# A change to a kernel

A Trainium2 kernel in Tile for eight cores. Each change is traced through the code before it is run; then its result is given, and at the end why.

## The inputs

From the reference program:

~~~python
D_MODEL = 1024
BATCH = 1
SEQ = 512
DEPTH = 1
GRID_W = 64
CTX_LEN = 256
ATTN_HEADS = 8
ATTN_KV_HEADS = 2
ATTN_GROUP = ATTN_HEADS // ATTN_KV_HEADS
ATTN_HEAD_DIM = 64
WINDOW = 128
ATTN_BLOCK = 128
ROPE_BASE = 10000.0
DN_HEADS = 4
DN_HEAD_DIM = 128
DN_CONV = 5
DN_CHUNK = 64
ATTN_Q_W = ATTN_HEADS * ATTN_HEAD_DIM
ATTN_KV_W = ATTN_KV_HEADS * ATTN_HEAD_DIM
DN_W = DN_HEADS * DN_HEAD_DIM
MIX_W = ATTN_Q_W + DN_W
D_IN = ATTN_Q_W + 2 * ATTN_KV_W + 4 * DN_W + 4 * DN_HEADS
IN_SPLITS = (ATTN_Q_W, ATTN_Q_W + ATTN_KV_W, ATTN_Q_W + 2 * ATTN_KV_W,
             ATTN_Q_W + 2 * ATTN_KV_W + 3 * DN_W, ATTN_Q_W + 2 * ATTN_KV_W + 4 * DN_W)
PEER_HEADS = 8
PEER_N_KEYS = 128
PEER_EXPERTS = PEER_N_KEYS ** 2
PEER_KEY_HALF = 128
PEER_TOPK = 16
PEER_BLOCK = 128
DEEPNORM_ALPHA = (2 * DEPTH) ** 0.25
DEEPNORM_BETA = (8 * DEPTH) ** -0.25
LN_EPS = 1e-6
NEG_INF = -1e30
kernel_name = "hybrid_swa_gdn_peer_dit_layer"
_drawn_inputs = setup_float32
def setup_float32(seed: int = 0) -> dict:
    key = jax.random.key(0)
    ks = jax.random.split(key, 22)
    d = D_MODEL
    def nrm(k, shape, s):
        return jax.random.normal(k, shape, jnp.float32) * s
    dt = jnp.exp(jax.random.uniform(ks[9], (DEPTH, 2, DN_HEADS), jnp.float32,
                                    minval=math.log(1e-3), maxval=math.log(1e-1)))
    return {
        "x": nrm(ks[0], (BATCH, SEQ, d), 1.0),
        "c": nrm(ks[1], (BATCH, d), 1.0),
        "ctx": nrm(ks[2], (BATCH, CTX_LEN, d), 1.0),
        "c_ctx": nrm(ks[3], (d,), 1.0),
        "w_ada": nrm(ks[4], (DEPTH, d, 6 * d), d ** -0.5),
        "b_ada": nrm(ks[5], (DEPTH, 6 * d), 0.02),
        "w_in": nrm(ks[6], (DEPTH, d, D_IN), d ** -0.5),
        "conv_w": nrm(ks[7], (DEPTH, DN_CONV, 3 * DN_W), DN_CONV ** -0.5),
        "a_log": jnp.log(jax.random.uniform(ks[8], (DEPTH, 2, DN_HEADS), jnp.float32,
                                            minval=1.0, maxval=16.0)),
        "dt_bias": dt + jnp.log(-jnp.expm1(-dt)),
        "sink": nrm(ks[10], (DEPTH, ATTN_HEADS), 0.5),
        "dn_norm_w": 1.0 + nrm(ks[11], (DEPTH, DN_HEAD_DIM), 0.02),
        "w_out": nrm(ks[12], (DEPTH, MIX_W, d), MIX_W ** -0.5 * DEEPNORM_BETA),
        "ln1_g": 1.0 + nrm(ks[13], (DEPTH, d), 0.02),
        "ln1_b": nrm(ks[14], (DEPTH, d), 0.02),
        "peer_wq": nrm(ks[15], (DEPTH, d, PEER_HEADS * 2 * PEER_KEY_HALF), d ** -0.5),
        "peer_sub_keys": nrm(ks[16], (DEPTH, 2, PEER_N_KEYS, PEER_KEY_HALF), PEER_KEY_HALF ** -0.5),
        "peer_u": nrm(ks[17], (DEPTH, PEER_EXPERTS, d), d ** -0.5),
        "peer_v": nrm(ks[18], (DEPTH, PEER_EXPERTS, d), DEEPNORM_BETA),
        "ln2_g": 1.0 + nrm(ks[19], (DEPTH, d), 0.02),
        "ln2_b": nrm(ks[20], (DEPTH, d), 0.02),
    }
def setup_float32(seed=0):
    import zlib
    import numpy as np
    out = dict(_drawn_inputs(seed))
    spreads = {}
    factors = {'sink': 8.0, 'dn_norm_w': 4.209, 'ln2_g': 2.84, 'ln2_b': 2.949}
    for name, (base, spread) in spreads.items():
        noise = np.random.default_rng([zlib.crc32(name.encode()), seed]).standard_normal(out[name].shape)
        drawn = base * np.exp(spread * noise) if base else spread * noise
        out[name] = jnp.asarray(drawn.astype(out[name].dtype))
    for name, factor in factors.items():
        out[name] = (out[name] * factor).astype(out[name].dtype)
    return out
def setup_inputs():
    return {k: jnp.asarray(v).astype(jnp.bfloat16) for k, v in setup_float32(0).items()}
~~~

## The kernel

This version passes the check below. Parts that the changes do not touch are left out, as marked.

~~~python
import numpy as np
import concourse.bass as bass
from concourse import mybir
ACT = mybir.ActivationFunctionType
ALU = mybir.AluOpType
AX = mybir.AxisListType
F32 = mybir.dt.float32
BF = mybir.dt.bfloat16
FH = mybir.dt.float16
I32 = mybir.dt.int32
G8 = [list(range(8))]
ALPHA = 2.0 ** 0.25
EPS = 1e-6
NEG = -1e30
CAND = [(0, 1, 16), (1, 1, 8), (2, 1, 5), (3, 1, 4), (4, 1, 3), (5, 3, 2), (8, 8, 1)]
NC_ = sum(n * m for _, n, m in CAND)
def input_shard_spec():
    e8 = ("core_a", "core_b", "hbm")
    return {
        "peer_u": (None, e8, None),
        "peer_v": (None, e8, None),
        "peer_wq": (None, None, e8),
        "sink": (None, e8),
        "a_log": (None, "hbm", ("core_a", "core_b")),
        "dt_bias": (None, "hbm", ("core_a", "core_b")),
    }
def _tables():
# ... lines 28 to 37 left out
    for d in range(2):
        tok = n if d == 0 else 511 - n
        for m in range(128):
            f = m % 64
            pos = tok // 64 if f < 32 else tok % 64
            a = pos * fr[f % 16]
            rope[d, m, 0] = np.cos(a)
            rope[d, m, 1] = np.sin(a) * (-1.0 if f % 32 < 16 else 1.0)
    i = np.arange(128)
    same = (i[:, None] // 64) == (i[None, :] // 64)
# ... lines 48 to 67 left out
    for r in range(128):
        if r < 64:
            mh[r, 8, r] = 1
            mh[r, 9, r + 64] = 1
        else:
            mh[r, 10, r - 64] = 1
            mh[r, 11, r] = 1
# ... lines 75 to 81 left out
    for d in range(2):
        for r in range(49):
            vid[d, r, r] = 1
        for j in range(5):
            for s in range(3):
                jj = j if d == 0 else 4 - j
                vid[d, 49 + j * 3 + s, 49 + jj * 3 + s] = 1
    ii = np.zeros((128, 2 * 256), np.float64)
    ii[:, :256] = np.tile(np.arange(128), 2)[None]
# ... lines 91 to 93 left out
def kernel(tc, ins, outs):
    import ml_dtypes
    nc = tc.nc
    T = _tables()
    out = outs[0]
    V, S, P, PE, SY = nc.vector, nc.scalar, nc.gpsimd, nc.tensor, nc.sync
# ... lines 100 to 109 left out
    def coll(o, i, stream=None, **kw):
        red = "reduce" in kw
        with tc.collective(replica_groups=G8, shared_outs=[o], shared_ins=[i] if red else [], sems=1, stream=stream) as cc:
            (recv,) = cc.sems
            inc = cc.remote_dma_broadcast_einops(o, i, remote_sem=recv, **kw)
            cc.wait_inc(recv, inc, acquire=[o], acquire_for_writing=[i] if red else [])
    cp = tc.alloc_tile_pool(name="cp", bufs=1)
    fp = tc.alloc_tile_pool(name="fp", bufs=1)
    up = tc.alloc_tile_pool(name="up", bufs=5)
    e1 = tc.alloc_tile_pool(name="e1", bufs=1)
    ps = tc.alloc_tile_pool(name="ps", bufs=4, space=bass.MemoryType.PSUM)
    psu = tc.alloc_tile_pool(name="psu", bufs=1, space=bass.MemoryType.PSUM)
    psa = tc.alloc_tile_pool(name="psa", bufs=1, space=bass.MemoryType.PSUM)
    ps2 = tc.alloc_tile_pool(name="ps2", bufs=1, space=bass.MemoryType.PSUM)
    def bank(shape, dt=F32, name="bk"):
        return ps.tile(shape, dt, tag="bk", name=name)
    def abank(shape, dt=F32):
        return psa.tile(shape, dt, tag="ab", name="ab")
    ubt = psu.tile([128, 1024], BF, name="ub")
    def ubank(shape, dt=F32):
        v = ubt[:]
        if dt != BF:
            v = v.bitcast(dt)
        a, b = shape[1:]
        return v[:, 0:a * b].rearrange("p (a b) -> p a b", b=b)
    S.preload_act_table_set("natural_log_exp_and_others")
    vrows = fp.tile([64, 128], BF, name="vrows")
    crows = fp.tile([16, 128], BF, name="crows")
    SY.dma_start(out=crows[0:8, :], in_=ins["c"][0].rearrange("(a p) -> a p", p=128))
    SY.dma_start(out=crows[8:16, :], in_=ins["c_ctx"][:].rearrange("(a p) -> a p", p=128))
    vid = fp.tile([64, 64], BF, name="vid")
# ... lines 141 to 143 left out
        S.dma_start(out=vrows[16 + 8 * n:24 + 8 * n, :], in_=ins[nm][0].rearrange("(a p) -> a p", p=128))
    S.dma_start(out=vrows[48:49, :], in_=ins["dn_norm_w"][:])
    for s in range(3):
        S.dma_start(out=vrows[49 + s:64:3, :], in_=ins["conv_w"][0][:, bass.ds(head * 128 + 512 * s, 128)])
    badar = fp.tile([1, 6, 128], BF, name="badar")
    S.dma_start(out=badar[:], in_=ins["b_ada"][:].rearrange("o (g n) -> o g n", g=6)[:, :, bass.ds(pid * 128, 128)])
    wad = e1.tile([128, 2, 8, 128], BF, name="wad")
    wada_v = ins["w_ada"][0].rearrange("(kt p) (g n) -> p g kt n", p=128, g=6)
    def load_wad(g, e):
        e.dma_start(out=wad[:, g], in_=wada_v[:, g, :, bass.ds(pid * 128, 128)])
    pdir = cp.tile([128, 3, 128], FH, name="pdir")
    x_sb = e1.tile([128, 6, 1024], BF, name="x_sb")
# ... lines 156 to 162 left out
    mb = cp.tile([128, 6, 128], BF, name="mb")
    SY.dma_start(out=mb[:], in_=dr["mb"][:])
    mh = cp.tile([128, 13, 128], FH, name="mh")
    c32 = cp.tile([128, 5, 128], F32, name="c32")
    w_in = ins["w_in"][0].rearrange("(kt p) n -> p kt n", p=128)
    wg = fp.tile([128, 8, 3, 128], BF, name="wg")
    for s in (1, 2, 0):
        SY.dma_start(out=wg[:, :, s, :], in_=w_in[:, :, bass.ds(head * 128 + 768 + 512 * s, 128)])
    wt = fp.tile([128, 8, 146], BF, name="wt")
    S.dma_start(out=wt[:, :, 130:146], in_=w_in[:, :, 2816:2832])
    S.dma_start(out=wt[:, :, 0:64], in_=w_in[:, :, bass.ds(kvh * 64 + 640, 64)])
    S.dma_start(out=wt[:, :, 64:128], in_=w_in[:, :, bass.ds(pid * 64 + 2304, 64)])
    SY.dma_start(out=c32[:], in_=dr["c32"][:])
    SY.dma_start(out=mh[:], in_=dr["mh"][:])
    wA = fp.tile([128, 8, 128], BF, name="wA")
    S.dma_start(out=wA[:, :, 0:64], in_=w_in[:, :, bass.ds(pid * 64, 64)])
    S.dma_start(out=wA[:, :, 64:128], in_=w_in[:, :, bass.ds(kvh * 64 + 512, 64)])
    small = cp.tile([128, 3], BF, name="small")
    S.dma_start(out=small[:, 0:1], in_=ins["a_log"][0].to_broadcast([128, 1]))
    S.dma_start(out=small[:, 1:2], in_=ins["dt_bias"][0].to_broadcast([128, 1]))
    S.dma_start(out=small[:, 2:3], in_=ins["sink"][:].to_broadcast([128, 1]))
    rope = fp.tile([128, 2, 512], FH, name="rope")
    SY.dma_start(out=rope[:], in_=dr["rope"][bass.ds(dirv, 1)].rearrange("o a b c -> (o a) b c"))
    xown = fp.tile([64, 1024], BF, name="xown")
    SY.dma_start(out=xown[:], in_=ins["x"][0][bass.ds(pid * 64, 64), :])
    wad2 = []
    for g in (2, 4):
        wt_ = up.tile([128, 2, 8, 128], BF, tag="ur", name="wad2")
        for i in range(2):
            SY.dma_start(out=wt_[:, i], in_=wada_v[:, g + i, :, bass.ds(pid * 128, 128)])
            wad2.append(wt_[:, i])
    w_out = fp.tile([128, 8, 1024], BF, name="w_out")
    SY.dma_start(out=w_out[:], in_=ins["w_out"][0].rearrange("(f p) d -> p f d", p=128))
    wq = fp.tile([128, 8, 256], BF, name="wq")
    SY.dma_start(out=wq[:], in_=ins["peer_wq"][0].rearrange("(kt p) n -> p kt n", p=128))
    keys = fp.tile([128, 2, 128], BF, name="keys")
    SY.dma_start(out=keys[:], in_=ins["peer_sub_keys"][0].rearrange("x k d -> k x d"))
    ii = cp.tile([128, 512], I32, name="ii")
    SY.dma_start(out=ii[:], in_=dr["ii"][:])
    u_raw = []
    for q in range(8):
        ur = up.tile([128, 2, 1024], BF, tag="ur", name="ur")
        SY.dma_start(out=ur[:], in_=ins["peer_u"][0][q * 256:(q + 1) * 256, :].rearrange("(t p) d -> p t d", p=128))
        u_raw.append(ur)
    idb = mb[:, 0]
    oneb = mb[:, 1]
    idh = mh[:, 0]
    tri, blk, one32, id32 = c32[:, 0], c32[:, 1], c32[:, 2], c32[:, 3]
    cst = cp.tile([128, 4], F32, name="cst")
# ... lines 212 to 217 left out
    cv = fp.tile([128, 16], F32, name="cv")
    V.tensor_copy(out=cv[:], in_=vps0[:])
    sc_e = fp.tile([128, 16], F32, name="sc_e")
# ... lines 221 to 223 left out
    scv = fp.tile([128, 16], FH, name="scv")
    V.tensor_mul(scv[:], sc_e[:], cv[:])
    scv2 = scv[:].rearrange("p (c k) -> p k c", c=2)
    one_r = fp.tile([1, 2], BF, name="one_r")
    V.memset(one_r[:], 1.0)
    def ada(gs, name):
        ap_ = bank([128, 8, 2])
        for n, g in enumerate(gs):
            PE.matmul(ap_[:, n, :], lhsT=badar[:, g, :], rhs=one_r[:], start=True, stop=False)
            for k in range(8):
                PE.matmul(ap_[:, n, :], lhsT=wad[:, g, k, :] if g < 2 else wad2[g - 2][:, k, :], rhs=scv2[:, k, :], start=False, stop=(k == 7))
        a = fp.tile([128, len(gs), 2], F32, name="ada" + name)
        V.tensor_copy(out=a[:], in_=ap_[:, 0:len(gs), :])
        return a
    a1 = ada([0, 1], "1")
    V.tensor_scalar_add(a1[:, 1, :], a1[:, 1, :], 1.0)
    ag1 = cp.tile([128, 8, 4], F32, name="ag1")
    coll(ag1[:], a1[:].rearrange("p g c -> p (g c)"), repeat="R p f -> S p R f")
    st = fp.tile([128, 6, 2, 6], F32, name="st")
    mv = fp.tile([128, 6, 2], F32, name="mv")
    rs = fp.tile([128, 6], F32, name="rs")
    xh = e1.tile([128, 6, 1024], FH, name="xh")
# ... lines 246 to 255 left out
    hT = fp.tile([128, 8, 768], FH, name="hT")
    for dt in range(8):
        pt = bank([128, 768], FH)
        for t in range(6):
            PE.transpose(pt[:, t * 128:(t + 1) * 128], xh[:, t, dt * 128:(dt + 1) * 128], pdir[:, 0])
        V.tensor_scalar(hT[:, dt, 0:512], pt[:, 0:512], ag1[:, dt, 2:3], ag1[:, dt, 0:1], op0=ALU.mult, op1=ALU.add)
        S.activation(hT[:, dt, 512:768], pt[:, 512:768], ACT.Identity, bias=ag1[:, dt, 1:2], scale=ag1[:, dt, 3:4])
    vps = bank([128, 64], BF)
    PE.transpose(vps[:], vrows[:], vid[:])
    vec = cp.tile([128, 64], F32, name="vec")
    V.tensor_copy(out=vec[:], in_=vps[:])
    V.tensor_copy(out=wt[:, :, 128:129], in_=wt[:, :, bass.ds(pid // 2 + dirv * 4 + 130, 1)])
    V.tensor_copy(out=wt[:, :, 129:130], in_=wt[:, :, bass.ds(pid // 2 + dirv * 4 + 138, 1)])
    wB = fp.tile([128, 8, 128], BF, name="wB")
# ... lines 270 to 273 left out
    dg = fp.tile([128, 15, 128], BF, name="dg")
    for j in range(15):
        P.tensor_scalar(dg[:, j, :], idb, vec[:, 49 + j:50 + j], None, op0=ALU.mult)
    cin = fp.tile([128, 3, 776], FH, name="cin", tag="big1")
    for lo, hi in ((0, 2), (514, 518), (774, 776)):
        P.memset(cin[:, :, lo:hi], 0.0)
    tokp = fp.tile([128, 6, 130], F32, name="tokp")
    act3 = fp.tile([128, 3, 768], FH, name="act3")
    def mm8(o, l, r):
        for k in range(8):
            PE.matmul(o, lhsT=l(k), rhs=r(k), start=(k == 0), stop=(k == 7))
# ... lines 285 to 287 left out
        V.tensor_copy(out=tokp[:, t], in_=tp[:])
    ET = mybir.EngineType
    act_order = tc.manual_schedule(engines={ET.Activation})
    act_order.__enter__()
    gt_ = fp.tile([128, 9, 6], F32, name="gt_")
    braw, araw = tokp[:, :, 128], tokp[:, :, 129]
    lnb, spa, beta, gg, nab, gam, bexp, kfac, egl = (gt_[:, i] for i in range(9))
    V.tensor_scalar_add(spa, araw, small[:, 1:2])
    def softplus(o, x, sgn):
        V.scalar_tensor_tensor(nab, x, -1.0, x, op0=ALU.mult, op1=ALU.min)
        S.activation(nab, nab, ACT.Exp)
        S.activation(nab, nab, ACT.Ln, bias=cst[:, 3:4])
        V.tensor_scalar(o, x, sgn, 0.0, op0=ALU.mult, op1=ALU.max)
        V.tensor_add(o, o, nab)
    softplus(gg, spa, 1.0)
    na = fp.tile([128, 1], F32, name="na")
# ... lines 304 to 306 left out
    S.activation(beta, lnb, ACT.Exp, scale=-1.0)
# ... lines 308 to 310 left out
        V.tensor_copy(out=cin[:, s, 518:774], in_=pc[:])
        px = bank([128, 512])
        mm8(px[:], lambda k: wg[:, k, s, :], lambda k: hT[:, k, 0:512])
        V.tensor_copy(out=cin[:, s, 2:514], in_=px[:])
    gm = fp.tile([128, 6, 2], F32, name="gm")
    V.memset(gm[:], 0.0)
    V.tensor_copy(out=gm[0:64, :, 0], in_=gg[0:64])
    V.tensor_copy(out=gm[64:128, :, 1], in_=gg[64:128])
# ... lines 319 to 322 left out
    V.tensor_copy(out=gam, in_=gps[:, 0:6])
    gtot = fp.tile([128, 12], F32, name="gtot")
# ... lines 325 to 327 left out
    e2 = tc.alloc_tile_pool(name="e2", bufs=1, reuse_waits="tile")
    act_order.__exit__(None, None, None)
    order = tc.manual_schedule(engines={ET.Activation, ET.PE, ET.DVE})
    order.__enter__()
    sq = e2.tile([128, 2, 768], BF, name="sq")
    for s in (1, 0, 2):
# ... lines 334 to 342 left out
    az = fp.tile([128, 4, 128], FH, name="az")
# ... lines 344 to 349 left out
    def bc(ap, n):
        return ap.unsqueeze(1).to_broadcast([128, n, 128])
    wqT = fp.tile([128, 2, 1024], BF, name="wqT", tag="big1")
    keyT = fp.tile([128, 2, 128], BF, name="keyT")
    M_ = cp.tile([128, 8, 256], FH, name="M_")
    uT = cp.tile([128, 8, 2048], BF, name="uT")
    qkr = e2.tile([128, 768], FH, name="qkr")
    klo = e2.tile([64, 768], FH, name="klo")
    rt = e2.tile([128, 2, 512], F32, name="rt")
    am = fp.tile([128, 4, 6], F32, name="am")
    sk32 = fp.tile([128, 1], F32, name="sk32")
    pex = e2.tile([128, 2, 640], FH, name="pex")
    pT_ = e2.tile([128, 2, 5, 128], FH, name="pT_")
    V.tensor_copy(out=sk32[:], in_=small[:, 2:3])
    ut_ = {}
    def f_keys():
        ut_["p"] = ubank([128, 2, 128], BF)
        for x in range(2):
            PE.transpose(ut_["p"][:, x], keys[:, x], idb)
    def f_keys_e():
        S.copy(keyT[:], ut_["p"])
    def f_wq(x):
        ut_["p"] = ubank([128, 8, 128], BF)
        for k in range(8):
            PE.transpose(ut_["p"][:, k], wq[:, k, x * 128:(x + 1) * 128], idb)
    def f_wq_e(x):
        pw = ut_["p"]
        S.copy(wqT[:, x, 0:512], pw[:, 0:4].rearrange("p a b -> p (a b)"))
        V.tensor_copy(out=wqT[:, x, 512:1024], in_=pw[:, 4:8].rearrange("p a b -> p (a b)"))
    def f_M(d2):
        ut_["p"] = ubank([128, 4, 128])
        for i in range(2):
            for x in range(2):
                PE.matmul(ut_["p"][:, 2 * i + x], lhsT=wqT[:, x, tsl(2 * d2 + i)], rhs=keyT[:, x], start=True, stop=True)
    def f_M_e(d2):
        S.copy(M_[:, 2 * d2:2 * d2 + 2], ut_["p"].rearrange("p (i x) k -> p i (x k)", x=2))
    def f_u(et):
        ut_["p"] = ubank([128, 8, 128], BF)
        for dt in range(8):
            PE.transpose(ut_["p"][:, dt], u_raw[et // 2][:, et % 2, tsl(dt)], idb)
    def f_u_e(et):
        S.copy(uT[:, 0:4, tsl(et)], ut_["p"][:, 0:4])
        V.tensor_copy(out=uT[:, 4:8, tsl(et)], in_=ut_["p"][:, 4:8])
    at_ = {}
    def a_mm(w):
        at_["p"] = abank([128, 512])
        if w == 2:
            mm8(at_["p"][:, 0:256], lambda k: wA[:, k, :], lambda k: hT[:, k, 512:768])
        else:
            mm8(at_["p"][:], lambda k: (wA, wB)[w][:, k, :], lambda k: hT[:, k, 0:512])
    def a_ev(w):
        if w == 2:
            P.tensor_tensor(qkr[:, 0:512], rt[:, 0], rt[:, 1], op=ALU.add)
            S.copy(qkr[64:128, 512:768], at_["p"][64:128, 0:256])
            P.dma_start(out=klo[:], in_=qkr[64:128, :])
        else:
            V.tensor_tensor(rt[:, w], at_["p"][:], rope[:, w], op=ALU.mult)
    def blks(b):
        return [x for x in (b - 1, b, b + 1) if 0 <= x < 4]
    def a_lg(b):
        at_["lg"] = lg = ps2.tile([128, 1024], F32, tag="lg", name="lg")
        off = 512 - 128 * len(blks(b))
        for n, kb in enumerate(blks(b)):
            o0 = off + 128 * n
            PE.matmul(lg[:, o0:o0 + 128], lhsT=qkr[0:64, tsl(b)], rhs=klo[:, tsl(kb)], start=True, stop=(kb == b))
            if kb != b:
                PE.matmul(lg[:, o0:o0 + 128], lhsT=idb, rhs=mb[:, 4 if kb < b else 5], start=False, stop=True)
        PE.matmul(lg[:, 512:768], lhsT=qkr[0:64, tsl(b)], rhs=klo[:, 512:768], start=True, stop=True)
    def a_sm(b):
        off = 512 - 128 * len(blks(b))
        L = at_["lg"][:, off:768]
        V.reduce_max(am[:, b, 0:1], L, axis=AX.X)
        V.tensor_scalar(am[:, b, 1:2], am[:, b, 0:1], 0.125, sk32[:], op0=ALU.mult, op1=ALU.max)
        V.tensor_scalar_mul(am[:, b, 2:3], am[:, b, 1:2], -1.0)
        S.activation(pex[:, b % 2, 0:768 - off], L, ACT.Exp, scale=0.125, bias=am[:, b, 2:3], accum_out=am[:, b, 3:4])
        S.activation(am[:, b, 4:5], sk32[:], ACT.Exp, bias=am[:, b, 2:3])
    def a_tr(b):
        at_["pp"] = pp = abank([128, 5, 128], FH)
        nb = len(blks(b)) + 2
        for i in range(nb):
            PE.transpose(pp[:, i], pex[:, b % 2, i * 128:(i + 1) * 128], idh)
    def a_pt(b):
        pp = at_["pp"]
        nb = len(blks(b)) + 2
        V.tensor_add(am[:, b, 5:6], am[:, b, 3:4], am[:, b, 4:5])
        V.reciprocal(am[:, b, 5:6], am[:, b, 5:6])
        V.tensor_copy(out=pT_[:, b % 2, 0:nb], in_=pp[:, 0:nb])
    def a_av(b):
        at_["pav"] = pav = abank([128, 64])
        nb = len(blks(b)) + 2
        for i, kb in enumerate(blks(b) + [4, 5]):
            PE.matmul(pav[:], lhsT=pT_[:, b % 2, i], rhs=vat[:, kb], start=(i == 0), stop=(i == nb - 1))
    def a_az(b):
        V.tensor_scalar(az[:, b, 0:64], at_["pav"][:], am[:, b, 5:6], None, op0=ALU.mult)
    rbs, snds = {}, {}
    def x_flip(g):
        src = (o_, az)[g]
        at_["pf"] = pf = abank([128, 512])
        for b in range(4):
            PE.matmul(pf[:, tsl(b)], lhsT=src[:, b], rhs=pdir[:, 1], start=True, stop=False)
            PE.matmul(pf[:, tsl(b)], lhsT=src[:, 3 - b], rhs=pdir[:, 2], start=False, stop=True)
    def x_send(g):
        pf = at_["pf"]
        snds[g] = e2.tile([128, 8, 64], FH, name="snd%d" % g)
        (S.copy if g else V.tensor_copy)(snds[g][:], pf[:].rearrange("p (s j) -> p s j", s=8))
        rbs[g] = e2.tile([128, 8, 64], FH, name="rb%d" % g)
        coll(rbs[g][:], snds[g][:], rearrange="R p S f -> S p R f")
    def K1():
        ubk["k"] = pk = abank([128, 6, 128], FH)
        for t in (4, 5, 0, 1, 2, 3):
            PE.transpose(pk[:, t], kn[:, tsl(t)], idh)
    def K3():
        ubk["v"] = pv = ubank([128, 6, 128], FH)
        for t in (4, 5, 0, 1, 2, 3):
            PE.transpose(pv[:, t], act3[:, 2, tsl(t)], idh)
    def K1e():
        V.tensor_tensor(kbg[:], ubk["k"][:], bexp.unsqueeze(2).to_broadcast([128, 6, 128]), op=ALU.mult)
    def K2e():
        V.tensor_tensor(kd[:], ubk["k"][:], kfac.unsqueeze(2).to_broadcast([128, 6, 128]), op=ALU.mult)
    def K3e():
        V.tensor_tensor(vb[:], ubk["v"], beta.unsqueeze(2).to_broadcast([128, 6, 128]), op=ALU.mult)
    ubk = {}
    qA, qU = [], []
    def go(u=True, a=True):
        for q, on in ((qA, a), (qU, u)):
            if on and q:
                for f, arg in q.pop(0):
                    f(*arg)
    def goU():
        go(True, False)
    nln = fp.tile([128, 12], F32, name="nln")
    rln = fp.tile([128, 12], F32, name="rln")
    pns = []
    for s in (1, 0):
        n0, nt = (0, 6) if s == 1 else (6, 4)
        pn = bank([128, 8])
        for t in range(nt):
            PE.matmul(pn[:, t:t + 1], lhsT=sq[:, s, t * 128:(t + 1) * 128], rhs=oneb[:, 0:1], start=True, stop=True)
        S.activation(nln[:, n0:n0 + nt], pn[:, 0:nt], ACT.Ln, bias=cst[:, 0:1])
        V.tensor_scalar(rln[:, n0:n0 + nt], nln[:, n0:n0 + nt], -0.5, 0.0 if s == 1 else float(np.log(128.0 ** -0.5)), op0=ALU.mult, op1=ALU.add)
    rk, rq = rln[:, 0:6], rln[:, 6:10]
    colk = fp.tile([128, 6], F32, name="colk")
    colu = fp.tile([128, 4], F32, name="colu")
    bl = fp.tile([128, 6], F32, name="bl")
    ngam = fp.tile([128, 4], F32, name="ngam")
    V.tensor_sub(colk[:], gam, rk)
    V.tensor_sub(bl[:], gam, lnb)
    V.tensor_add(bl[:], bl[:], rk)
    V.tensor_add(egl, egl, rk)
    V.tensor_add(colu[:], gam[:, 0:4], rq)
    V.tensor_sub(ngam[:], rk[:, 0:4], gam[:, 0:4])
    decL = e2.tile([128, 6, 128], FH, name="decL")
    decU = e2.tile([128, 4, 128], FH, name="decU")
    egr = e2.tile([128, 512], FH, name="egr")
    Am = e2.tile([128, 6, 128], FH, name="Am")
    U = e2.tile([128, 6, 128], FH, name="U")
    Tm = e2.tile([128, 6, 128], FH, name="Tm")
    Xm = e2.tile([128, 6, 128], FH, name="Xm")
    qkT = e2.tile([128, 4, 128], FH, name="qkT")
    kbg = e2.tile([128, 6, 128], FH, name="kbg")
    kd = e2.tile([128, 6, 128], FH, name="kd")
    vb = e2.tile([128, 6, 128], FH, name="vb")
    a_mm(0)
    a_ev(0)
    pkks = {}
    for n, g in enumerate(prs):
        pl = bank([128, 2, 128])
        for i, t in enumerate(range(g.start, g.stop)):
            PE.matmul(pl[:, i], lhsT=colk[:, t:t + 1].to_broadcast([128, 128]), rhs=id32, start=True, stop=False)
            PE.matmul(pl[:, i], lhsT=idb, rhs=mb[:, 3], start=False, stop=True)
        for i, t in enumerate(range(g.start, g.stop)):
            S.activation(decL[:, t], pl[:, i], ACT.Exp, scale=-1.0, bias=bl[:, t:t + 1])
    a_mm(1)
    for n, g in enumerate(prs):
        pkk = bank([128, 2, 128])
        for i, t in enumerate(range(g.start, g.stop)):
            PE.matmul(pkk[:, i], lhsT=kn[:, tsl(t)], rhs=kn[:, tsl(t)], start=True, stop=True)
        V.tensor_tensor(Am[:, g], pkk[:], decL[:, g], op=ALU.mult)
        pkks[n] = pkk
    S.activation(kfac, egl, ACT.Exp)
    S.activation(bexp, bl[:], ACT.Exp)
    a_ev(1)
    a_mm(2)
    a_ev(2)
    for n, g in enumerate(prs):
        pat = bank([128, 2, 128], FH)
        for i, t in enumerate(range(g.start, g.stop)):
            PE.transpose(pat[:, i], Am[:, t], idh)
        V.tensor_tensor(Tm[:, g], Am[:, g], bc(mh[:, 7], 2), op=ALU.mult)
        V.tensor_tensor(U[:, g], pat[:], bc(mh[:, 1], 2), op=ALU.mult)
        V.tensor_tensor(U[:, g], U[:, g], bc(idh, 2), op=ALU.add)
        V.tensor_tensor(Tm[:, g], Tm[:, g], bc(idh, 2), op=ALU.add)
    gtI = e2.tile([128, 12, 128], FH, name="gtI")
    MT = gtI
    P.tensor_tensor(gtI[:], idh.unsqueeze(1).to_broadcast([128, 12, 128]), gtot[:].unsqueeze(2).to_broadcast([128, 12, 128]), op=ALU.mult)
    vat = e2.tile([128, 6, 64], FH, name="vat")
    P.tensor_copy(out=vat[:], in_=tokp[:, :, 0:64])
    def ada_b():
        at_["ada"] = ap_ = abank([128, 8, 2])
        for n, g in enumerate((2, 3, 4, 5)):
            PE.matmul(ap_[:, n, :], lhsT=badar[:, g, :], rhs=one_r[:], start=True, stop=False)
            for k in range(8):
                PE.matmul(ap_[:, n, :], lhsT=wad2[n][:, k, :], rhs=scv2[:, k, :], start=False, stop=(k == 7))
    def ada_e():
        a2c = fp.tile([128, 4], F32, name="a2c")
        V.tensor_copy(out=a2c[:], in_=at_["ada"][:, 0:4, 0])
        V.tensor_scalar_add(a2c[:, 2:3], a2c[:, 2:3], 1.0)
        coll(ag2[:], a2c[:], repeat="R p f -> S p R f")
    ag2 = cp.tile([128, 8, 4], F32, name="ag2")
    qA += [[(K1e, ())], [(K3e, ())], [(K2e, ())], [(ada_b, ())], [(ada_e, ())], [(a_lg, (0,))], [(a_sm, (0,))]]
    for b in range(4):
        qA.append([(a_az, (b - 1,))] * (b > 0) + [(a_tr, (b,))] + [(a_lg, (b + 1,))] * (b < 3))
        qA.append([(a_pt, (b,))] + [(a_sm, (b + 1,))] * (b < 3))
        qA.append([(a_av, (b,))])
    qA += [[(a_az, (3,))], [(x_flip, (1,))], [(x_send, (1,))]]
    qU += [[], [], [(f_keys, ())], [(f_keys_e, ())]]
    for f, e, n in ((f_wq, f_wq_e, range(2)), (f_u, f_u_e, range(10)), (f_M, f_M_e, range(4)), (f_u, f_u_e, range(10, 16))):
        for i in n:
            qU += [[(f, (i,))], [(e, (i,))]]
    K1()
    K3()
    for l in range(5):
        pX, pUT = [], []
        for n, g in enumerate(prs):
            pX.append(bank([128, 2, 128]))
            for i, t in enumerate(range(g.start, g.stop)):
                PE.matmul(pX[-1][:, i], lhsT=Am[:, t], rhs=U[:, t], start=True, stop=True)
            V.tensor_tensor(Xm[:, g], pX[n][:], bc(mh[:, 2 + l], 2), op=ALU.mult)
        go()
        for n, g in enumerate(prs):
            pU = bank([128, 4, 128])
            pUT.append(pU)
            for i, t in enumerate(range(g.start, g.stop)):
                PE.matmul(pU[:, i], lhsT=idh, rhs=U[:, t], start=True, stop=False)
                PE.matmul(pU[:, i], lhsT=Tm[:, t], rhs=Xm[:, t], start=False, stop=True)
            if l < 4:
                for i, t in enumerate(range(g.start, g.stop)):
                    PE.matmul(pU[:, 2 + i], lhsT=idh, rhs=Tm[:, t], start=True, stop=False)
                    PE.matmul(pU[:, 2 + i], lhsT=Xm[:, t], rhs=Tm[:, t], start=False, stop=True)
            S.copy(U[:, g], pUT[n][:, 0:2])
            if l < 4:
                (S.copy if n == 1 else V.tensor_copy)(Tm[:, g], pUT[n][:, 2:4])
            if n != 1:
                go()
    u_ = e2.tile([128, 6, 128], FH, name="u_")
    w_ = e2.tile([128, 6, 128], FH, name="w_")
    wT = e2.tile([128, 4, 128], FH, name="wT")
    St = e2.tile([128, 12, 128], FH, name="St")
    order_c = [8, 9, 10, 11] + list(range(8))
    def uw(g):
        pw_ = bank([128, 4, 128])
        for i, t in enumerate(range(g.start, g.stop)):
            PE.matmul(pw_[:, i], lhsT=U[:, t], rhs=kbg[:, t], start=True, stop=True)
            PE.matmul(pw_[:, 2 + i], lhsT=U[:, t], rhs=vb[:, t], start=True, stop=True)
        S.copy(w_[:, g], pw_[:, 0:2])
        V.tensor_copy(out=u_[:, g], in_=pw_[:, 2:4])
    def mt(g):
        t0 = g.start
        for h in range(2):
            pm = bank([128, 2, 128])
            for i in range(2):
                PE.matmul(pm[:, i], lhsT=w_[hs2[h], t0 + i], rhs=kd[hs2[h], t0 + i], start=True, stop=True)
            V.tensor_tensor(MT[:, 2 * t0 + h:2 * t0 + 4:2], gtI[:, 2 * t0 + h:2 * t0 + 4:2], pm[:], op=ALU.subtract)
    def chain(n):
        c = order_c[n]
        t, h = c // 2, c % 2
        pS = bank([128, 128])
        PE.matmul(pS[:], lhsT=kd[hs2[h], t], rhs=u_[hs2[h], t], start=True, stop=(n == 0))
        if n > 0:
            PE.matmul(pS[:], lhsT=MT[:, c], rhs=St[:, c], start=False, stop=True)
        V.tensor_copy(out=St[:, order_c[n + 1]], in_=pS[:])
    uw(prs[0])
    uw(prs[1])
    go()
    mt(prs[0])
    chain(0)
    uw(prs[2])
    chain(1)
    go()
    mt(prs[1])
    chain(2)
    mt(prs[2])
    chain(3)
    go()
    qd = e2.tile([128, 512], FH, name="qd")
    vn = e2.tile([128, 4, 128], FH, name="vn")
    o_ = e2.tile([128, 4, 128], FH, name="o_")
    St2 = St[:].rearrange("p (t h) e -> p t h e", h=2)
    hold = {}
    def o_pre(k):
        if k == 0:
            hold["pwt"] = pwt = bank([128, 4, 128])
            for t in range(4):
                PE.matmul(pwt[:, t], lhsT=kbg[:, t], rhs=U[:, t], start=True, stop=True)
            S.copy(wT[:], pwt[:])
        elif k in (1, 2):
            if k == 1:
                hold["pr"] = bank([128, 4, 128])
            for t in (2 * k - 2, 2 * k - 1):
                PE.matmul(hold["pr"][:, t], lhsT=colu[:, t:t + 1].to_broadcast([128, 128]), rhs=id32, start=True, stop=True)
            if k == 2:
                S.activation(egr[:], hold["pr"][:].rearrange("p a b -> p (a b)"), ACT.Exp)
                P.tensor_tensor(qd[:], qn[:, 0:512], egr[:], op=ALU.mult)
        elif k in (3, 4):
            if k == 3:
                hold["pu"] = bank([128, 4, 128])
            for t in (2 * k - 6, 2 * k - 5):
                PE.matmul(hold["pu"][:, t], lhsT=colu[:, t:t + 1].to_broadcast([128, 128]), rhs=id32, start=True, stop=False)
                PE.matmul(hold["pu"][:, t], lhsT=idb, rhs=mb[:, 2], start=False, stop=True)
                S.activation(decU[:, t], hold["pu"][:, t], ACT.Exp, bias=ngam[:, t:t + 1])
        else:
            pq = bank([128, 4, 128])
            for t in range(4):
                PE.matmul(pq[:, t], lhsT=kn[:, tsl(t)], rhs=qn[:, tsl(t)], start=True, stop=True)
            V.tensor_tensor(qkT[:], pq[:], decU[:], op=ALU.mult)
    def o_part(t0):
        pws = bank([128, 2, 2, 128])
        for i in range(2):
            PE.matmul(pws[:, i], lhsT=wT[:, t0 + i], rhs=St2[:, t0 + i], start=True, stop=True)
        V.tensor_tensor(vn[0:64, t0:t0 + 2], u_[0:64, t0:t0 + 2], pws[0:64, :, 0], op=ALU.subtract)
        V.tensor_tensor(vn[64:128, t0:t0 + 2], u_[64:128, t0:t0 + 2], pws[64:128, :, 1], op=ALU.subtract)
        po = bank([128, 2, 2, 128])
        for i in range(2):
            t = t0 + i
            PE.matmul(po[:, i], lhsT=qd[:, tsl(t)], rhs=St2[:, t], start=True, stop=False)
            PE.matmul(po[:, i], lhsT=qkT[:, t], rhs=vn[:, t].unsqueeze(1).to_broadcast([128, 2, 128]), start=False, stop=True)
        S.copy(o_[0:64, t0:t0 + 2], po[0:64, :, 0])
        S.copy(o_[64:128, t0:t0 + 2], po[64:128, :, 1])
    for n in range(4, 11):
        chain(n)
        if n - 4 < 6:
            o_pre(n - 4)
        go()
        if n == 9:
            o_part(0)
            go()
    o_part(2)
    go()
    while qA:
        go()
    x_flip(0)
    goU()
    x_send(0)
    goU()
    goU()
    goU()
    xT = e2.tile([128, 8, 64], F32, name="xT")
    pxo = bank([128, 8, 64], BF)
    for dt in range(8):
        PE.transpose(pxo[:, dt], xown[:, tsl(dt)], mb[0:64, 0, 0:64])
    V.tensor_scalar_mul(xT[:], pxo[:], ALPHA)
    gt2r = cp.tile([128, 256], F32, name="gt2r")
    goU()
    pg = bank([128, 256])
    for dt in range(8):
        PE.matmul(pg[dt // 2 * 32:dt // 2 * 32 + 32, dt % 2 * 128:dt % 2 * 128 + 128], lhsT=ag2[:, dt, 3:4].to_broadcast([128, 32]), rhs=id32,
                  start=True, stop=True, tile_position=(0, dt // 2 * 32))
    S.copy(gt2r[:], pg[:])
    goU()
    B8 = [128, 8, 64]
    def dvec(ap):
        return ap.unsqueeze(2).to_broadcast(B8)
    def tvec(ap):
        return ap.unsqueeze(1).to_broadcast(B8)
    ex4 = e2.tile([128, 4, 8, 64], FH, name="ex4")
# ... lines 715 to 717 left out
    pat_ = abank([128, 2, 4, 64])
    PE.matmul(pat_[:, 0], lhsT=mh[:, 8], rhs=ev, start=True, stop=False)
    PE.matmul(pat_[:, 0], lhsT=mh[:, 9], rhs=od, start=False, stop=True)
    PE.matmul(pat_[:, 1], lhsT=mh[:, 10], rhs=ev, start=True, stop=False)
    PE.matmul(pat_[:, 1], lhsT=mh[:, 11], rhs=od, start=False, stop=True)
    cat = e2.tile([128, 8, 64], FH, name="cat", tag="vb")
    S.copy(cat[:, 0:4], pat_[:, 0])
    zw = e2.tile([128, 4, 64], F32, name="zw", tag="Am")
    V.tensor_scalar(zw[:], pat_[:, 1], vec[:, 48:49], None, op0=ALU.mult)
    goU()
    r1a = e2.tile(B8, FH, name="r1a", tag="rt")
    py0 = abank([128, 8, 64])
    for dt in range(8):
        for f in range(4):
            PE.matmul(py0[:, dt], lhsT=w_out[:, f, tsl(dt)], rhs=cat[:, f], start=(f == 0), stop=(f == 3))
    goU()
    t32 = e2.tile(B8, F32, name="t32", tag="gtI")
    V.tensor_tensor(t32[:], py0[:], dvec(ag2[:, :, 0]), op=ALU.mult)
    V.tensor_tensor(r1a[:], t32[:], xT[:], op=ALU.add)
    osum = e2.tile([128, 4, 64], F32, name="osum", tag="kbg")
    V.tensor_tensor(osum[:], rbs[0][:, 0::2], rbs[0][:, 1::2], op=ALU.add)
    osq = e2.tile([128, 4, 64], BF, name="osq", tag="w_")
    S.activation(osq[:], osum[:], ACT.Square)
# ... lines 741 to 743 left out
    rms = e2.tile([128, 4, 64], F32, name="rms", tag="Tm")
    goU()
    S.activation(rms[:], pms[:], ACT.Ln, bias=cst[:, 0:1], scale=1.0 / 128)
    S.activation(rms[:], rms[:], ACT.Exp, scale=-0.5)
    V.tensor_tensor(cat[:, 4:8], osum[:], rms[:], op=ALU.mult)
    py = bank([128, 8, 64])
    for dt in range(8):
        for f in range(4, 8):
            PE.matmul(py[:, dt], lhsT=w_out[:, f, tsl(dt)], rhs=cat[:, f], start=(f == 4), stop=(f == 7))
    goU()
    r1h = e2.tile(B8, FH, name="r1h")
    r1 = e2.tile(B8, FH, name="r1")
    V.tensor_tensor(r1h[:], py[:], dvec(ag2[:, :, 0]), op=ALU.mult)
    V.tensor_tensor(r1[:], r1h[:], r1a[:], op=ALU.add)
    def lnT(src, out_ap, i, sub=None):
        xq = e2.tile(B8, BF, name="lxq", tag="decL")
# ... lines 760 to 765 left out
        m = e2.tile([128, 4, 64], F32, name="lm", tag="Xm")
        m16 = e2.tile([128, 2, 64], FH, name="lm16", tag="decU")
# ... lines 768 to 770 left out
        V.tensor_scalar_max(m[:, 2], m[:, 2], 0.0)
        goU()
        S.activation(m[:, 3], m[:, 2], ACT.Ln, bias=cst[:, 0:1])
        S.activation(m16[:, 1], m[:, 3], ACT.Exp, scale=-0.5)
        V.tensor_copy(out=m16[:, 0], in_=m[:, 0])
        d = e2.tile(B8, FH, name="ld", tag="sq")
# ... lines 777 to 780 left out
    x1 = cp.tile(B8, FH, name="x1")
    d1 = lnT(r1[:], None, 0)
    V.tensor_tensor(x1[:], d1[:], ex4[:, 1], op=ALU.add)
    h2 = cp.tile([128, 4, 8, 16], FH, name="h2")
    d2 = lnT(x1[:], None, 2)
    q4 = lambda ap: ap.rearrange("p d (q l) -> p d q l", q=4)
    V.tensor_tensor(h2[:].rearrange("p q d l -> p d q l"), q4(d2[:]), q4(ex4[:, 3]), op=ALU.add)
    h2g = cp.tile([128, 8, 512], FH, name="h2g")
    coll(h2g[:], h2[:].rearrange("p q d l -> p (q d l)"), repeat="R p f -> S p R f")
    S.preload_act_table_set("gelu_and_others")
    x1r = cp.tile([128, 2, 256], F32, name="x1r")
    px1 = bank([128, 2, 256])
    for dt in range(8):
        for h in range(2):
            PE.matmul(px1[dt // 2 * 32:dt // 2 * 32 + 32, h, dt % 2 * 128:dt % 2 * 128 + 128], lhsT=x1[:, dt, h * 32:h * 32 + 32], rhs=idh,
                      start=True, stop=True, tile_position=(0, dt // 2 * 32))
    S.mul(x1r[:], px1[:], ALPHA)
    while qU:
        goU()
    order.__exit__(None, None, None)
    if _dbg is not None:
        for n, t in (("hT", hT), ("Am", Am), ("U", U), ("St", St[:, 0:8]), ("o_", o_), ("az", az), ("x1", x1), ("M_", M_)):
            _dbg(n, t if isinstance(t, bass.AP) else t[:])
    ps2.release()
    psa.release()
# ... lines 806 to 812 left out
def peer(tc, nc, cp, out, L):
    V, S, P, PE, SY = nc.vector, nc.scalar, nc.gpsimd, nc.tensor, nc.sync
    coll, h2g, M_, uT, ii, mh, cst, ins, gt2r, x1r, c32, dr = (L[k] for k in ("coll", "h2g", "M_", "uT", "ii", "mh", "cst", "ins", "gt2r", "x1r", "c32", "dr"))
    pp = tc.alloc_tile_pool(name="pp", bufs=1, reuse_waits="tile")
    wp = tc.alloc_tile_pool(name="wp", bufs=2, reuse_waits="tile")
    v_sb = pp.tile([128, 16, 1024], BF, name="v_sb")
    sel = pp.tile([48, 24, 128], FH, name="sel")
# ... lines 820 to 822 left out
    ln2r = pp.tile([128, 2, 256], BF, name="ln2r")
# ... lines 824 to 826 left out
    ps = tc.alloc_tile_pool(name="psb", bufs=6, space=bass.MemoryType.PSUM)
    pso = tc.alloc_tile_pool(name="pso", bufs=2, space=bass.MemoryType.PSUM)
    def bank(shape, dt=F32):
        return ps.tile(shape, dt, tag="bk", name="bk")
    tsl = lambda t: slice(t * 128, (t + 1) * 128)
    idh = mh[:, 0]
    cm = pp.tile([128, 2], I32, name="cm")
    V.memset(cm[:, 0:1], -128)
    V.memset(cm[:, 1:2], 127)
    cb = pp.tile([128, NC_], F32, name="cb")
    V.tensor_copy(out=cb[:], in_=ii[:, 256:256 + NC_])
    io = pp.tile([128, 128, 16], FH, name="io")
    P.tensor_copy(out=io[:], in_=mh[:, 12].unsqueeze(2).to_broadcast([128, 128, 16]))
    h2q = pp.tile([128, 8, 4, 8, 16], FH, name="h2q")
    h2v = h2g[:].rearrange("p r (q d l) -> p q d r l", q=4, d=8)
    act = pp.tile([128, 16, 512], FH, name="act")
    sE = pp.tile([128, 4, 256], F32, name="sE")
    st_ = {}
    def scores(q):
        (V.tensor_copy if q % 2 == 0 else S.copy)(h2q[:, :, q], h2v[:, q])
        sp = bank([128, 256])
        for dt in range(8):
            PE.matmul(sp[:], lhsT=h2q[:, dt, q].rearrange("p r l -> p (r l)"), rhs=M_[:, dt, :], start=(dt == 0), stop=(dt == 7))
        st_["sp", q] = sp
    def topk(q):
        V.scalar_tensor_tensor(sE[:, q].bitcast(I32), st_["sp", q][:].bitcast(I32), cm[:, 0:1], ii[:, 0:256], op0=ALU.bitwise_and, op1=ALU.bitwise_or)
        VX = wp.tile([128, 2, 2, 16], F32, name="VX")
        tm = wp.tile([128, 2, 128], F32, name="tm")
# ... lines 855 to 861 left out
        ix = wp.tile([128, 2, 16], I32, name="ix")
        V.tensor_scalar(ix[:], VX[:, :, 0, :].bitcast(I32), cm[:, 1:2], None, op0=ALU.bitwise_and)
        V.tensor_scalar(VX[:, 0, 1, :], ix[:, 0], 128.0, None, op0=ALU.mult)
        V.tensor_copy(out=VX[:, 1, 1, :], in_=ix[:, 1])
        C = wp.tile([128, 2, NC_], F32, name="C")
        V1, V2 = VX[:, 0], VX[:, 1]
        off = 0
        for a, na, nb in CAND:
            if nb == 1:
                V.tensor_tensor(C[:, :, off:off + na], V1[:, :, a:a + na], V2[:, :, 0:1].to_broadcast([128, 2, na]), op=ALU.add)
            else:
                V.tensor_tensor(C[:, :, off:off + na * nb].rearrange("p k (a b) -> p k a b", a=na), V1[:, :, a:a + na].unsqueeze(3).to_broadcast([128, 2, na, nb]),
                                V2[:, :, 0:nb].unsqueeze(2).to_broadcast([128, 2, na, nb]), op=ALU.add)
            off += na * nb
        m16 = wp.tile([128, 16], F32, name="m16")
        tm2 = wp.tile([128, NC_], F32, name="tm2")
        V.max(m16[:, 0:8], C[:, 0])
        ex = wp.tile([128, NC_], F32, name="ex")
        V.tensor_scalar(ex[:], C[:, 0], m16[:, 0:1], None, op0=ALU.subtract)
        th = wp.tile([128, NC_], F32, name="th")
# ... lines 882 to 884 left out
        sl_ = wp.tile([128, NC_], F32, name="sl_")
        V.tensor_scalar(sl_[:], C[:, 0], m16[:, 15:16], None, op0=ALU.is_ge)
        K = wp.tile([128, 2, NC_], F32, name="K")
        V.scalar_tensor_tensor(K[:, 0], cb[:], 16384.0, C[:, 1], op0=ALU.mult, op1=ALU.add)
        V.tensor_tensor(K[:, 0], K[:, 0], sl_[:], op=ALU.mult)
        kk = wp.tile([128, 2, 16], F32, name="kk")
        tm3 = wp.tile([128, 2, NC_], F32, name="tm3")
        V.max(kk[:, 0, 0:8], K[:, 0])
        V.tensor_scalar(ex[:], th[:], -1.0, 1.0, op0=ALU.mult, op1=ALU.add)
        V.match_replace(tm3[:, 0], kk[:, 0, 0:8], K[:, 0], -1.0)
        V.reciprocal(ex[:], ex[:])
        V.max(kk[:, 0, 8:16], tm3[:, 0])
        V.scalar_tensor_tensor(ex[:], th[:], 1.0, ex[:], op0=ALU.add, op1=ALU.mult)
        ki = wp.tile([128, 3, 16], I32, name="ki")
        V.tensor_copy(out=ki[:, 0], in_=kk[:, 0, :])
        z = wp.tile([128, 1], F32, name="z")
# ... lines 901 to 907 left out
        r3 = wp.tile([128, 3, 16], FH, name="r3")
        V.tensor_copy(out=r3[:, 0:2, :], in_=ki[:, 1:3])
        V.tensor_tensor(K[:, 1], ex[:], cb[:], op=ALU.add)
        V.tensor_tensor(K[:, 1], K[:, 1], sl_[:], op=ALU.mult)
        cf = wp.tile([128, 16], F32, name="cf")
        V.tensor_copy(out=cf[:], in_=ki[:, 0])
# ... lines 914 to 919 left out
    def lists(q):
        prt = bank([48, 128], FH)
        PE.transpose(prt[:], st_["r3", q][:].rearrange("p a b -> p (a b)"), idh)
        rS = wp.tile([48, 8, 16], FH, name="rS")
        S.copy(rS[:], prt[:].rearrange("p (s l) -> p s l", s=8))
        rR = wp.tile([48, 8, 16], FH, name="rR")
        coll(rR[:], rS[:], rearrange="R p S l -> S p R l")
        st_["rR", q] = rR
    def spread(q):
        pl = bank([128, 3, 16])
        for kd in range(3):
            for R in range(8):
                PE.matmul(pl[:, kd], lhsT=sel[:, kd * 8 + R, :], rhs=st_["rR", q][:, R, :], start=(R == 0), stop=(R == 7))
        li = wp.tile([128, 3, 16], FH, name="li")
        S.copy(li[:], pl[:])
        st_["li", q] = li
    def onehot(q):
        li = st_["li", q]
        Ba = wp.tile([128, 128, 16], FH, name="Ba")
        Aa = wp.tile([128, 128, 16], FH, name="Aa")
        bc = lambda x: x.unsqueeze(1).to_broadcast([128, 128, 16])
        V.tensor_tensor(Aa[:], io[:], bc(li[:, 0]), op=ALU.is_equal)
        V.tensor_tensor(Aa[:], Aa[:], bc(li[:, 2]), op=ALU.mult)
        V.tensor_tensor(Ba[:], io[:], bc(li[:, 1]), op=ALU.is_equal)
        st_["AB", q] = Aa, Ba
    def wmm(q):
        Aa, Ba = st_["AB", q]
        ws = wp.tile([128, 8, 16, 16], FH, name="ws")
        for c in range(4):
            pw = bank([128, 4, 128])
            for i in range(4):
                PE.matmul(pw[:, i], lhsT=Ba[:, :, c * 4 + i], rhs=Aa[:, :, c * 4 + i], start=True, stop=True)
            S.copy(ws[:, :, :, c * 4:c * 4 + 4].rearrange("p s l j -> p j s l"), pw[:].rearrange("p j (s l) -> p j s l", s=8))
        wr = pp.tile([128, 8, 16, 16], FH, name="wr%d" % q)
        coll(wr[:].rearrange("p r l j -> p r (l j)"), ws[:].rearrange("p s l j -> p s (l j)"), rearrange="R p S f -> S p R f")
        st_["wr", q] = wr
    def actmm(e):
        pa = bank([128, 512])
        for dt in range(8):
            PE.matmul(pa[:], lhsT=uT[:, dt, tsl(e)], rhs=h2q[:, dt].rearrange("p q r l -> p (q r l)"), start=(dt == 0), stop=(dt == 7))
        st_["pa", e] = pa
    def gelu(e):
        S.activation(act[:, e], st_["pa", e][:], ACT.Gelu)
    def gmul(q):
        Gt = wp.tile([128, 16, 8, 16], FH, name="Gt")
        V.tensor_tensor(Gt[:], st_["wr", q][:].rearrange("p r l j -> p l r j"), act[:, :, tsl(q)].rearrange("p e (r j) -> p e r j", r=8), op=ALU.mult)
        st_["Gt", q] = Gt
    rs_sb = [pp.tile([128, 256], BF, name="rs_sb%d" % h) for h in range(2)]
    def vmm(q, part):
        hh = part // 2
        if part % 2 == 0:
            st_["po", q, hh] = pso.tile([128, 512], F32, tag="po", name="po")
        po = st_["po", q, hh]
        for e in range(part % 2 * 8, part % 2 * 8 + 8):
            PE.matmul(po[:], lhsT=st_["Gt", q][:, e].rearrange("p r j -> p (r j)"), rhs=v_sb[:, e, hh * 512:(hh + 1) * 512], start=(e == 0), stop=(e == 15))
    def vout(q, hh):
        ob = wp.tile([128, 2, 256], BF, name="ob")
        for i in range(2):
            S.copy(ob[:, i], st_["po", q, hh][:, i * 256:(i + 1) * 256])
            r0 = (hh * 2 + i) * 32 + (q % 2) * 16
            coll(rs_sb[q // 2][r0:r0 + 16, :], ob[:, i], reduce="R (S h) n -> S h n", op=ALU.add)
    def final(h):
        y = pp.tile([128, 256], F32, name="y%d" % h)
        V.tensor_tensor(y[:], rs_sb[h][:], gt2r[:], op=ALU.mult)
        V.tensor_tensor(y[:], y[:], x1r[:, h], op=ALU.add)
        st = pp.tile([128, 6], F32, name="st%d" % h)
        V.bn_stats(st[:], y[:])
        mv = pp.tile([128, 8], F32, name="mv%d" % h)
        V.bn_aggr(mv[:, 0:2], st[:])
        V.scalar_tensor_tensor(mv[:, 1:2], mv[:, 0:1], mv[:, 0:1], mv[:, 1:2], op0=ALU.mult, op1=ALU.add)
        pmv = bank([128, 2])
        PE.matmul(pmv[:], lhsT=c32[:, 4], rhs=mv[:, 0:2], start=True, stop=True)
        V.tensor_copy(out=mv[:, 2:4], in_=pmv[:])
# ... lines 993 to 998 left out
        yo = pp.tile([128, 256], BF, name="yo%d" % h)
        V.tensor_tensor(yo[:], y[:], ln2r[:, 1], op=ALU.add)
        st_["yo", h] = yo
    def send(h):
        yo = st_["yo", h]
        yg = pp.tile([128, 8, 256], BF, name="yg%d" % h)
        coll(yg[:], yo[:], repeat="R p f -> S p R f")
        ov = out[0].rearrange("(r h t) (q f) -> h q t r f", h=2, t=32, q=4)
        for qd in range(4):
            (SY if qd % 2 else S).dma_start(out=ov[h, qd], in_=yg[qd * 32:qd * 32 + 32])
    ev = []
    def at(t, f, *a):
        ev.append((t, len(ev), f, a))
    D, W = 8.2, 3.7
# ... lines 1013 to 1078 left out
    ET = mybir.EngineType
    with tc.manual_schedule(engines={ET.PE, ET.Activation, ET.DVE, ET.Pool}):
        for _, _, f, a in ev:
# ... lines 1082 to 1089 left out
~~~

## The check

Each version is built for the chip and then run in the instruction-level simulator with its race detector on. The run must end, and the outputs must be finite and agree with the reference within bounds. A version can fail by a data race, a semaphore race, a deadlock, NaN or inf, wrong values, a read of memory that it has not written, or a refusal by the build. The simulator fills memory that was never written with NaN and refuses most reads of bytes that still belong to an earlier tile. Tile gives a tile its slot at its first write; tiles of one tag take their slots in the order in which the code first writes them, while other ready work may be reordered; a deadlock over slots is found when the kernel is built.

## Change 1, to the kernel above

~~~diff
--- before.py
+++ after.py
@@ -9,6 +9,7 @@
 FH = mybir.dt.float16
 I32 = mybir.dt.int32
 G8 = [list(range(8))]
+NU = 5
 ALPHA = 2.0 ** 0.25
 EPS = 1e-6
 NEG = -1e30
@@ -509,8 +510,7 @@
     kbg = e2.tile([128, 6, 128], FH, name="kbg")
     kd = e2.tile([128, 6, 128], FH, name="kd")
     vb = e2.tile([128, 6, 128], FH, name="vb")
-    a_mm(0)
-    a_ev(0)
+    order.__exit__(None, None, None)
     pkks = {}
     for n, g in enumerate(prs):
         pl = bank([128, 2, 128])
@@ -519,7 +519,6 @@
             PE.matmul(pl[:, i], lhsT=idb, rhs=mb[:, 3], start=False, stop=True)
         for i, t in enumerate(range(g.start, g.stop)):
             S.activation(decL[:, t], pl[:, i], ACT.Exp, scale=-1.0, bias=bl[:, t:t + 1])
-    a_mm(1)
     for n, g in enumerate(prs):
         pkk = bank([128, 2, 128])
         for i, t in enumerate(range(g.start, g.stop)):
@@ -528,9 +527,6 @@
         pkks[n] = pkk
     S.activation(kfac, egl, ACT.Exp)
     S.activation(bexp, bl[:], ACT.Exp)
-    a_ev(1)
-    a_mm(2)
-    a_ev(2)
     for n, g in enumerate(prs):
         pat = bank([128, 2, 128], FH)
         for i, t in enumerate(range(g.start, g.stop)):
@@ -556,18 +552,13 @@
         V.tensor_scalar_add(a2c[:, 2:3], a2c[:, 2:3], 1.0)
         coll(ag2[:], a2c[:], repeat="R p f -> S p R f")
     ag2 = cp.tile([128, 8, 4], F32, name="ag2")
-    qA += [[(K1e, ())], [(K3e, ())], [(K2e, ())], [(ada_b, ())], [(ada_e, ())], [(a_lg, (0,))], [(a_sm, (0,))]]
-    for b in range(4):
-        qA.append([(a_az, (b - 1,))] * (b > 0) + [(a_tr, (b,))] + [(a_lg, (b + 1,))] * (b < 3))
-        qA.append([(a_pt, (b,))] + [(a_sm, (b + 1,))] * (b < 3))
-        qA.append([(a_av, (b,))])
-    qA += [[(a_az, (3,))], [(x_flip, (1,))], [(x_send, (1,))]]
-    qU += [[], [], [(f_keys, ())], [(f_keys_e, ())]]
-    for f, e, n in ((f_wq, f_wq_e, range(2)), (f_u, f_u_e, range(10)), (f_M, f_M_e, range(4)), (f_u, f_u_e, range(10, 16))):
-        for i in n:
-            qU += [[(f, (i,))], [(e, (i,))]]
+    ada_b()
+    ada_e()
     K1()
+    K1e()
+    K2e()
     K3()
+    K3e()
     for l in range(5):
         pX, pUT = [], []
         for n, g in enumerate(prs):
@@ -575,7 +566,6 @@
             for i, t in enumerate(range(g.start, g.stop)):
                 PE.matmul(pX[-1][:, i], lhsT=Am[:, t], rhs=U[:, t], start=True, stop=True)
             V.tensor_tensor(Xm[:, g], pX[n][:], bc(mh[:, 2 + l], 2), op=ALU.mult)
-        go()
         for n, g in enumerate(prs):
             pU = bank([128, 4, 128])
             pUT.append(pU)
@@ -584,13 +574,10 @@
                 PE.matmul(pU[:, i], lhsT=Tm[:, t], rhs=Xm[:, t], start=False, stop=True)
             if l < 4:
                 for i, t in enumerate(range(g.start, g.stop)):
-                    PE.matmul(pU[:, 2 + i], lhsT=idh, rhs=Tm[:, t], start=True, stop=False)
-                    PE.matmul(pU[:, 2 + i], lhsT=Xm[:, t], rhs=Tm[:, t], start=False, stop=True)
+                    PE.matmul(pU[:, 2 + i], lhsT=Xm[:, t], rhs=Tm[:, t], start=True, stop=True)
             S.copy(U[:, g], pUT[n][:, 0:2])
             if l < 4:
-                (S.copy if n == 1 else V.tensor_copy)(Tm[:, g], pUT[n][:, 2:4])
-            if n != 1:
-                go()
+                V.tensor_tensor(Tm[:, g], Tm[:, g], pUT[n][:, 2:4], op=ALU.add)
     u_ = e2.tile([128, 6, 128], FH, name="u_")
     w_ = e2.tile([128, 6, 128], FH, name="w_")
     wT = e2.tile([128, 4, 128], FH, name="wT")
@@ -620,17 +607,14 @@
         V.tensor_copy(out=St[:, order_c[n + 1]], in_=pS[:])
     uw(prs[0])
     uw(prs[1])
-    go()
     mt(prs[0])
     chain(0)
     uw(prs[2])
     chain(1)
-    go()
     mt(prs[1])
     chain(2)
     mt(prs[2])
     chain(3)
-    go()
     qd = e2.tile([128, 512], FH, name="qd")
     vn = e2.tile([128, 4, 128], FH, name="vn")
     o_ = e2.tile([128, 4, 128], FH, name="o_")
@@ -679,20 +663,36 @@
         chain(n)
         if n - 4 < 6:
             o_pre(n - 4)
-        go()
         if n == 9:
             o_part(0)
-            go()
-    o_part(2)
-    go()
-    while qA:
-        go()
+        o_part(2)
+    for w in range(3):
+        a_mm(w)
+        a_ev(w)
+    for b in range(4):
+        a_lg(b)
+        a_sm(b)
+        a_tr(b)
+        a_pt(b)
+        a_av(b)
+        a_az(b)
+    f_keys()
+    f_keys_e()
+    for f, e, n in ((f_wq, f_wq_e, range(2)), (f_M, f_M_e, range(4)), (f_u, f_u_e, range(NU))):
+        for i in n:
+            f(i)
+            e(i)
+    qU.clear()
+    for i in range(NU, 16):
+        qU += [[(f_u, (i,))], [(f_u_e, (i,))]]
+    order = tc.manual_schedule(engines={ET.Activation, ET.PE, ET.DVE})
+    order.__enter__()
+    x_flip(1)
+    x_send(1)
     x_flip(0)
-    goU()
     x_send(0)
-    goU()
-    goU()
-    goU()
+    for _ in range(6):
+        goU()
     xT = e2.tile([128, 8, 64], F32, name="xT")
     pxo = bank([128, 8, 64], BF)
     for dt in range(8):
~~~

### Trace

1. The hunks in order.
 - `NU = 5`: a module constant.
 - `a_mm(0)`, `a_ev(0)` removed, `order.__exit__` moved in: the manual order of ScalarE, TensorE and VectorE ends early.
 - `a_mm(1)` removed.
 - `a_ev(1)`, `a_mm(2)`, `a_ev(2)` removed: `qkr`, `klo`, `rt`, tag "ab".
 - The `qA`/`qU` filling is replaced by direct `ada_b`, `ada_e`, `K1`, `K1e`, `K2e`, `K3`, `K3e`: "ab", `ubt`, `kbg`, `kd`, `vb`.
 - `go()` calls removed in the `l` loop. `Tm` gets a VectorE add in place of the identity matmul into `pU[:, 2 + i]`.
 - `go()` removed around `uw`/`mt`/`chain`.
 - In `for n in range(4, 11)`: the `go()` calls go, and `o_part(2)` changes indentation. Attention, `f_keys`, `f_wq`, `f_M` and `NU` of the `f_u` calls follow as straight code, `qU` is refilled, and a new manual order is opened.

2. Does the early exit leave the later exit unmatched? A new `order` is entered before `x_flip(1)`, and the final `order.__exit__(None, None, None)` closes that one. Balanced.

3. Are the K reads served? `K1()` transposes `kn` into an "ab" bank, with `K1e` and `K2e` reading `ubk["k"]` next. They use `bexp` and `kfac`, written by the two `S.activation` lines above. `ubk = {}` and the functions stand earlier. `K3` writes `ubt`, and `K3e` reads it. No other "ab" tile is written between `K1` and `K2e`. Before them, `ada_b` fills an "ab" tile and `ada_e` empties it; `ag2` is bound before the call. Closed.

4. Does the `Tm` change keep the recurrence? Before, PSUM held I·Tm + Xmᵀ·Tm and was copied. Now PSUM holds Xmᵀ·Tm with `start=True, stop=True`, and VectorE adds `Tm[:, g]` to `pUT[n][:, 2:4]`. One input is in PSUM, one in SBUF; the Trainium skill's PSUM page allows one PSUM tensor input. The output is fp16 in SBUF, over its own input at the same addresses. Shapes are [128, 2, 128] on both. The `U` update reads the old `Tm` in a matmul issued earlier in the text, so the in-place write is a tracked write after read. For `l = 4` the branch is skipped and columns 2 and 3 are not read. Closed.

5. The `n` loop, by indentation. The printed result is
 `for n in range(4, 11):` / `chain(n)` / `if n - 4 < 6: o_pre(n - 4)` / `if n == 9: o_part(0)` / `o_part(2)`.
 The added line has eight spaces, the same as `if n == 9:`, and `o_part(0)` has twelve. So `o_part(2)` belongs to the loop body and runs on every trip, n = 4 to 10: seven times, the first at n = 4. The removed line had four spaces and ran once after the loop. Is all that it reads written at n = 4?

6. State of `St` at the first call. `order_c = [8, 9, 10, 11, 0, 1, ..., 7]`, and `chain(n)` writes `St[:, order_c[n + 1]]`. Chains 0 to 3 write 9, 10, 11, 0; chain 4 writes `order_c[5]` = 1. So written columns are 0, 1, 9, 10, 11. `o_part(2)` uses `St2[:, t0 + i]` for t = 2, 3, which are columns 4, 5, 6, 7. These are written by chains 7, 8, 9 and 10 (`order_c[8..11]` = 4, 5, 6, 7). At n = 4 none of the four has a writer before the read. The first matmul in `o_part`, `lhsT=wT[:, 2], rhs=St2[:, 2]`, takes 256 unwritten columns of `St`.

7. The other operands at n = 4. `wT` is written by `o_pre(0)` in the same trip. `u_[:, 2:4]` is written by `uw(prs[...])`, called for all three groups. `qd` is written only in `o_pre(2)`, at n = 6, and `qkT` only in `o_pre(5)`, at n = 9. The second group of matmuls has `lhsT=qd[:, tsl(t)]` and `lhsT=qkT[:, t]`, both wholly without a writer at n = 4. Is there another write to `qd` or `qkT` earlier? `qkT` is allocated with the other `e2` tiles and `qd` just before `o_pre`; the only printed writes are `P.tensor_tensor(qd[:], ...)` and `V.tensor_tensor(qkT[:], ...)`. A tile receives its slot at its first write, so these two have none when first read.

8. Can reordering by the scheduler rescue it? The dependencies follow the order of the text: a read that stands before the write makes the write wait for it. Moving `o_part(2)`'s reads behind chain 10 would be contrary to that dependency. The middle trips do not help: at n = 7 `St` column 4 is new, but 5 to 7 are not; only at n = 10 is everything present, with chain 10 writing column 7. That last trip would overwrite `vn[:, 2:4]` and `o_[:, 2:4]` with the right values, so the results would be repaired at the end. The earlier reads remain, and the check counts such a read of unwritten memory as a failure in itself.

9. The remaining places. Is `o_part(0)` at n = 9 sound? Its columns 0 to 3 come from chains 3 to 6, and `o_pre(5)` has run in the same trip. Yes.
 Attention: `a_mm(w)`, `a_ev(w)` for w = 0, 1, 2 in turn. `rt` gets both halves before the GpSimd add, which touches only SBUF. In `a_ev(2)`, `qkr` is complete before the `klo` transfer. In each block, `a_sm` follows `a_lg`, and "ab" passes from `pp` to `pav` after `a_pt` has read `pp`. Closed.
 `f_M` follows both `f_wq` calls and `f_keys_e`, so `wqT` and `keyT` are written. `f_u(0)` to `f_u(4)` are direct, and et 5 to 15 give 22 `qU` entries; six `goU()` and later calls take them, and `while qU` empties the rest. All 16 columns of `uT` are covered.
 Slots of "ur": 2 `wad2` and 8 `ur` tiles in 5 slots. `ada_b` frees the first two, and `f_u` frees the rest in order. Closed.

10. Weighing. The one fault that stands is step 6 with step 7: the first trip of `o_part(2)` reads `St` columns 4 to 7, `qd` and `qkT` with no earlier write. It is certain on every schedule. NaN on the way could be the visible form if those reads ran unhindered, but the cause is the read of memory never written, and `qd` and `qkT` do not even hold a slot. The same cause could show already when the kernel is built. The forecast is failure by a read of unwritten memory.

Verdict before the run: it reads memory that it has not written, or goes out of bounds (chance of passing: 2 in 100).

### Result

The version read memory that it had not written, or went out of bounds.

~~~text
concourse.bass_interp.WorkerFailure: Worker process crashed during simulation: 1 (exit code 1), 2 (exit code 1), 3 (exit code 1), 4 (exit code 1), 5 (exit code 1), 6 (exit code 1), 7 (exit code 1), 8 (exit code 1)
Worker 1 raised RuntimeError: Attempt to read data for sbuf tensor St_1003 (id: 95) accessed memory that's uninitialized
(The other workers' errors are in this exception's `raised`, and on stderr.)
~~~

## Trying a fix

Step 6 found this fault, on the indentation read in step 5. The message's `St_1003` is `St`: at n = 4 the `rhs` of `o_part(2)` takes `St2[:, 2]`, columns 4 and 5, which chains 7 and 8 write later. `qd` and `qkT`, from step 7, share the cure.

~~~diff
--- before.py
+++ after.py
@@ -666,5 +666,5 @@
         if n == 9:
             o_part(0)
-        o_part(2)
+    o_part(2)
     for w in range(3):
         a_mm(w)
~~~

With four spaces `o_part(2)` runs once, after chain 10 has written column 7, `o_pre(2)` has written `qd` and `o_pre(5)` has written `qkT`. `o_part(0)` at n = 9 already had its operands. The call adds no tile or byte and drops six repeats. What is left is a fault hidden behind the crash, in the stretch without manual order or in the new order of the two sends; the trace found none there. Chance of passing: 88 in 100.

The patched version passed the check.

The run confirms that one call of `o_part(2)`, placed after the loop, clears the check; the patched version was not run on a chip. The patch cures the fault and gives up nothing of the change. A call under `if n == 10:` would serve too. If the forecast's "new order of the two sends" means their sequence, that is not new: `x_send(1)` came before `x_send(0)` already, since the `go()` calls had emptied `qA` before `x_flip(0)`.

## Why change 1 failed

The rule comes from the message and the stated check: a matmul's read of bytes that nothing has written fails, even where a later trip would overwrite what was computed from them. Before the change, the four-space `o_part(2)` after the loop kept every such read behind `chain(10)`, `o_pre(2)` and `o_pre(5)`.

On a chip (not run), the code confines early garbage to PSUM and to `vn[:, 2:4]` and `o_[:, 2:4]`, which the trip n = 10 rewrites from complete inputs before anything else reads them. The final values would stand, so only the checker objects.

The trace in hindsight. The forecast was right, for the right cause. Steps 5, 6 and 7 decided it, and they hold: the indentation, the columns and the missing writers.

The result settles the doubt in step 10: the build passed and the simulator stopped on `St`, before any NaN was reported. Step 7's remark that `qd` and `qkT` have no slot when first read is an inference that the message does not test. The patched version's pass supports the closings in steps 2, 3, 4 and 9. The finding in steps 5 and 6 rests on printed lines alone; steps 3, 7 and 9 also take `kn`, `prs` and the contents of `wB` as given, which left-out lines define or fill.

To carry over. When a change strips calls out of a loop and leaves or re-indents the one that followed it, read the new line's indentation and check, for the first trip, that everything the call reads already has its writer.
